# A change to a kernel

A Trainium2 kernel in Tile. Each change is traced through the code before it is run; then its result is given, and at the end why.

## The inputs

From the reference program:

~~~python
D_MODEL = 1024
BATCH = 1
SEQ = 1024
DEPTH = 1
GM_WIDTH = D_MODEL
GM_GROUPS = 8
GM_GROUP_DIM = GM_WIDTH // GM_GROUPS
GM_CHUNK = 128
SSM_D_INNER = 2 * D_MODEL
SSM_HEAD_DIM = 64
SSM_HEADS = SSM_D_INNER // SSM_HEAD_DIM
SSM_GROUPS = 8
SSM_HEADS_PER_GROUP = SSM_HEADS // SSM_GROUPS
SSM_STATE = 128
SSM_CONV = 4
SSM_CHUNK = 128
SSM_CONV_DIM = SSM_D_INNER + 2 * SSM_GROUPS * SSM_STATE
N_BRANCH = 2
SPLITS = (
    GM_WIDTH,
    2 * GM_WIDTH,
    3 * GM_WIDTH,
    3 * GM_WIDTH + SSM_D_INNER,
    3 * GM_WIDTH + SSM_D_INNER + SSM_CONV_DIM,
    3 * GM_WIDTH + SSM_D_INNER + SSM_CONV_DIM + SSM_HEADS,
    3 * GM_WIDTH + SSM_D_INNER + SSM_CONV_DIM + SSM_HEADS + D_MODEL,
)
N_IN = 3 * GM_WIDTH + SSM_D_INNER + SSM_CONV_DIM + SSM_HEADS + N_BRANCH * D_MODEL
EPS = 1e-6
kernel_name = "hybrid_gmlp_ssd_gated_merge"
_drawn_inputs = setup_inputs
def setup_inputs(seed: int = 0) -> dict:
    key = jax.random.key(seed)
    ks = jax.random.split(key, 24)
    nrm = jax.random.normal
    L, D = DEPTH, D_MODEL
    dt0 = jnp.exp(jax.random.uniform(ks[10], (L, SSM_HEADS), minval=np.log(1e-3), maxval=np.log(1e-1)))
    return {
        "x": nrm(ks[0], (BATCH, SEQ, D), jnp.float32),
        "c": nrm(ks[1], (BATCH, D), jnp.float32),
        "ada_w": nrm(ks[2], (L, D, 3 * D), jnp.float32) * D ** -0.5,
        "ada_b": 0.01 * nrm(ks[3], (L, 3 * D), jnp.float32),
        "norm_w": 1.0 + 0.1 * nrm(ks[4], (L, D), jnp.float32),
        "w_in": nrm(ks[5], (L, D, N_IN), jnp.float32) * D ** -0.5,
        "gm_ln_w": 1.0 + 0.1 * nrm(ks[6], (L, GM_WIDTH), jnp.float32),
        "gm_ln_b": 0.01 * nrm(ks[7], (L, GM_WIDTH), jnp.float32),
        "gm_ws": nrm(ks[8], (L, GM_GROUPS, GM_CHUNK, GM_CHUNK), jnp.float32) * GM_CHUNK ** -0.5,
        "gm_bs": 1.0 + 0.1 * nrm(ks[9], (L, GM_GROUPS, GM_CHUNK), jnp.float32),
        "conv_w": nrm(ks[11], (L, SSM_CONV, SSM_CONV_DIM), jnp.float32) * SSM_CONV ** -0.5,
        "conv_b": 0.01 * nrm(ks[12], (L, SSM_CONV_DIM), jnp.float32),
        "dt_bias": dt0 + jnp.log(-jnp.expm1(-dt0)),
        "a_log": jnp.log(jax.random.uniform(ks[13], (L, SSM_HEADS), minval=1.0, maxval=16.0)),
        "d_skip": 1.0 + 0.1 * nrm(ks[14], (L, SSM_HEADS), jnp.float32),
        "ssm_norm_w": 1.0 + 0.1 * nrm(ks[15], (L, SSM_D_INNER), jnp.float32),
        "w_proj_a": nrm(ks[16], (L, GM_WIDTH, D), jnp.float32) * GM_WIDTH ** -0.5,
        "w_proj_b": nrm(ks[17], (L, SSM_D_INNER, D), jnp.float32) * SSM_D_INNER ** -0.5,
        "w_out": nrm(ks[18], (L, D, D), jnp.float32) * D ** -0.5,
        "final_norm_w": 1.0 + 0.1 * nrm(ks[19], (D,), jnp.float32),
    }
def setup_inputs(seed=0):
    import zlib
    import numpy as np
    out = dict(_drawn_inputs(seed))
    spreads = {}
    factors = {'ada_b': 5.493,
     'gm_ln_w': 3.422,
     'gm_ln_b': 39.527,
     'conv_b': 24.003,
     'd_skip': 20.294,
     'gm_bs': 2.72}
    for name, (base, spread) in spreads.items():
        noise = np.random.default_rng([zlib.crc32(name.encode()), seed]).standard_normal(out[name].shape)
        drawn = base * np.exp(spread * noise) if base else spread * noise
        out[name] = __import__('jax').numpy.asarray(drawn.astype(out[name].dtype))
    for name, factor in factors.items():
        out[name] = (out[name] * factor).astype(out[name].dtype)
    return out
~~~

## The kernel

This version passes the check below. Parts that the changes do not touch are left out, as marked.

~~~python
from contextlib import ExitStack
import concourse.bass as bass
import concourse.tile as tile
from concourse import mybir
from concourse._compat import with_exitstack
from concourse.masks import make_identity
F32 = mybir.dt.float32
F32R = mybir.dt.float32r
I32 = mybir.dt.int32
AF = mybir.ActivationFunctionType
ALU = mybir.AluOpType
PSUM = bass.MemoryType.PSUM
DRAM = bass.MemoryType.DRAM
P = 128
D = 1024
S = 1024
KT = D // P
NCH = S // P
NG = 8
HPG = 4
NH = 32
HD = 64
EPS = 1e-6
COL_U, COL_V, COL_ZG = 0, 1024, 2048
COL_Z = 3072
COL_XBC = 5120
COL_DT = 9216
COL_GA, COL_GB = 9248, 10272
@with_exitstack
def hybrid_kernel(
    ctx: ExitStack,
    tc: tile.TileContext,
    x, c, ada_w, ada_b, norm_w, w_in, gm_ln_w, gm_ln_b, gm_ws, gm_bs, conv_w, conv_b,
    dt_bias, a_log, d_skip, ssm_norm_w, w_proj_a, w_proj_b, w_out, final_norm_w,
    out,
):
    nc = tc.nc
    V, A, G, PE = nc.vector, nc.scalar, nc.gpsimd, nc.tensor
    ctx.enter_context(nc.allow_non_contiguous_dma(reason="small parameter vectors"))
    x, out = x[0], out[0]
    ada_w, w_in, gm_ws, gm_bs = ada_w[0], w_in[0], gm_ws[0], gm_bs[0]
    w_proj_a, w_proj_b, w_out = w_proj_a[0], w_proj_b[0], w_out[0]
    dram = ctx.enter_context(tc.tile_pool(name="dram", bufs=1, space=DRAM))
    def dt_(shape, name):
        return dram.tile(shape, F32, name=name, tag=name)
    acs_d = dt_([NG, 4, HPG, 256], "acs_d")
    rs_d = [dt_([1, S], f"rs_d{g}") for g in range(NG)]
    v_d = dt_([NG, P, NCH * P], "v_d")
    ya_d = [dt_([P, S], f"ya_d{g}") for g in range(NG)]
    mt_d = [dt_([P, S], f"mt_d{g}") for g in range(NG)]
    yb_d = [dt_([P, S], f"yb_d{n}") for n in range(2 * NG)]
    wo_d = [dt_([P, D], f"wo_d{k}") for k in range(KT)]
    th_d = dt_([2 * D, S], "th_d")
    s_d = [dt_([P, 4, 6, 256], f"s_d{g}") for g in range(NG)]
    const = ctx.enter_context(tc.tile_pool(name="const", bufs=1))
    def cst(shape, name, dt=F32):
        return const.tile(shape, dt, name=name, tag=name)
    pin = tc.keep_in_program_order
    def mm(acc, l, r, first=True, last=True):
        pin(PE.matmul(acc, l, r, start=first, stop=last))
    def tp(dst, src, idn):
        pin(PE.transpose(dst, src, idn))
    def f32(t):
        return t.bitcast(F32)
    def load(dst, src):
        pin(nc.sync.dma_start(dst, src))
    def store(dst, src):
        nc.scalar.dma_start(dst, src)
    ident = cst([P, P], "ident")
    make_identity(nc, ident)
    ones = cst([P, P], "ones")
    G.memset(ones, 1.0)
    tri = cst([P, P], "tri")
    G.affine_select(out=tri, in_=ones, compare_op=ALU.is_ge, fill=0.0, base=0,
                    pattern=[[1, P]], channel_multiplier=-1)
    nhalf = cst([P, NCH], "nhalf")
    V.memset(nhalf, -0.5)
    def rsqrt(dst, v, tmp):
        V.tensor_scalar(dst.bitcast(I32), v.bitcast(I32), -0.5, float(0x5F3759DF),
                        op0=ALU.mult, op1=ALU.add)
        for _ in range(3):
            V.tensor_mul(tmp, dst, dst)
            V.scalar_tensor_tensor(tmp, tmp, -0.5, v, op0=ALU.mult, op1=ALU.mult)
            V.scalar_tensor_tensor(dst, tmp, 1.5, dst, op0=ALU.add, op1=ALU.mult)
    par = cst([P, P], "par")
    par2 = cst([P, P], "par2")
    cwt = cst([P, P], "cwt")
    dtb = cst([P, NH], "dtb")
    abc = cst([P, NH], "abc")
    dskt = cst([P, 16], "dskt")
    dsk = cst([P, NH], "dsk")
    sc = cst([P, KT], "sc")
    dthq = cst([P, NCH * NH], "dthq")
    dde = cst([P, NCH * NH], "dde")
    nacs = cst([P, NCH * NH], "nacs")
    cd = cst([P, NCH * NH], "cd")
    ssq = cst([P, NG * NCH], "ssq")
    conv_wt = cwt.rearrange("p (k i) -> p k i", k=4)
    conv_bt = par2[:, 0:32]
    snw = par2[:, 32:48]
    lnw = par2[:, 48:56]
    lnb = par2[:, 56:64]
    hpool = tc.tile_pool(name="hpool", bufs=1, reuse_waits="tile")
    hp = hpool.__enter__()
    BN = ("b11", "t2", "t3", "t1", "t4", "b21", "b22")
    bop = {}
    for nm in BN:
        bop[nm] = [[hp.tile([P, 512], F32R, name=f"{nm}{v}{k}", tag=f"{nm}{v}{k}") for k in range(4)] for v in "hl"]
    KS = (0, 4, 1, 5, 2, 6, 3, 7)
    W0 = 288
    NB0 = 3
    ps0 = tc.tile_pool(name="ps0", bufs=1, space=PSUM)
    psum0 = ps0.__enter__()
    def ax(name, tag="pm"):
        return psum0.tile([P, 512], F32, name=name, tag=tag, bufs=1)
    with tc.tile_pool(name="p0", bufs=1, reuse_waits="tile") as p0:
        pxs = {(0, 0): ax("px0_0", "px")}
        pp = ax("pp")
        accw = [psum0.tile([P, 1024], F32, name=f"acc{i}", tag=f"acc{i}") for i in range(NB0)]
        accs = [[t[:, 0:512], t[:, 512:1024]] for t in accw]
        xt = [p0.tile([P, D], F32, name=f"x{t}", tag=f"x{t}") for t in range(NCH)]
        aw, wk = {}, {}
        pms, mds, hhs = {}, {}, {}
        def aw_tile(n):
            return p0.tile([P, KT, 2, P], F32, name=f"aw{n}", tag="aw", bufs=2)
        def hf_tile(k, h):
            return p0.tile([P, 512], F32, name=f"hf{k}_{h}", tag="hf", bufs=8)
        aw[0] = aw_tile(0)
        hfs = {(0, 0): hf_tile(0, 0)}
        pk = p0.tile([P, P], F32, name="pk", tag="pk")
        V.memset(pk, 0.0)
        scz = p0.tile([P, KT, 32], F32, name="scz", tag="scz")
        V.memset(scz, 0.0)
        pkb = p0.tile([P, 2, P], F32, name="pkb", tag="pkb")
        V.memset(pkb[:, 0], 0.0)
        at = 0
        for src, n in [(c, 8), (norm_w, 8), (ada_b, 24)]:
            load(pk[at : at + n, :], src[0].rearrange("(r q) -> r q", q=P))
            at += n
        def load_aw(n):
            k = KS[n]
            if n:
                aw[n] = aw_tile(n)
            for j in range(2):
                load(aw[n][:, :, j, :],
                     ada_w[:, j * D + k * P : j * D + (k + 1) * P].rearrange("(k p) c -> p k c", p=P))
        def load_w0(n):
            k = KS[n]
            raw = p0.tile([P, W0], F32, name=f"w0r{n}", tag="w0r", bufs=2)
            hi = p0.tile([P, W0], F32R, name=f"w0h{n}", tag="w0h", bufs=2)
            lo = p0.tile([P, W0], F32R, name=f"w0l{n}", tag="w0l", bufs=2)
            load(raw, w_in[k * P : (k + 1) * P, COL_DT : COL_DT + W0])
            wk[n] = (raw, hi, lo)
        def split_w0(n):
            raw, hi, lo = wk[n]
            pin(A.copy(hi, raw))
            pin(V.tensor_sub(lo, raw, f32(hi)))
        def load_x(ts):
            for t in ts:
                load(xt[t], x[t * P : (t + 1) * P, :])
        load_x(range(4))
        load_aw(0)
        load_w0(0)
        load_x(range(4, NCH))
        load_aw(1)
        load_w0(1)
        at = 0
        for src, n in [(conv_b, 32), (ssm_norm_w, 16), (gm_ln_w, 8), (gm_ln_b, 8)]:
            load(pkb[at : at + n, 0], src[0].rearrange("(r q) -> r q", q=P))
            at += n
        load(pkb[:, 1], conv_w[0].rearrange("k (i q) -> (k i) q", q=P))
        tp(pp[:, 0:P], pk, ident)
        pin(V.tensor_copy(par, pp[:, 0:P]))
        pin(V.tensor_scalar_add(par[:, 24:32], par[:, 24:32], 1.0))
        pin(A.activation(sc, par[:, 0:8], AF.Tanh, scale=0.5))
        pin(V.scalar_tensor_tensor(sc, sc, 1.0, par[:, 0:8], op0=ALU.add, op1=ALU.mult))
        pin(V.tensor_scalar_mul(sc, sc, 0.5))
        pin(V.tensor_copy(scz[:, :, 0:1], sc.unsqueeze(2)))
        def matvec(n):
            pms[n] = pm = ax(f"pm{n}")
            for i in range(KT):
                q = i % 4
                mm(pm[32 * q : 32 * q + 32, 0:256], scz[:, i, :], aw[n][:, i].rearrange("p j c -> p (j c)"),
                   i < 4, i >= 4)
            row = p0.tile([P, 256], F32, name=f"row{n}", tag="row", bufs=2)
            pin(V.tensor_copy(row, pm[:, 0:256]) if n == 0 else A.copy(row, pm[:, 0:256]))
            mds[n] = row
        def modulation(n):
            k, pm, row = KS[n], pms[n], mds[n]
            for j in range(2):
                mm(pm[:, 256 + j : 257 + j], row[:, j * P : (j + 1) * P], ones[:, 0:1])
            md = p0.tile([P, 2], F32, name=f"md{n}", tag="md", bufs=3)
            pin(V.tensor_add(md[:, 0:1], pm[:, 256:257], par[:, 16 + k : 17 + k]))
            pin(V.scalar_tensor_tensor(md[:, 1:2], pm[:, 257:258], par[:, 24 + k : 25 + k], par[:, 8 + k : 9 + k],
                                       op0=ALU.add, op1=ALU.mult))
            mds[n] = md
        def transposes(n, h):
            k = KS[n]
            px = pxs[n, h] if n + h == 0 else ax(f"px{n}_{h}", "px")
            for i in range(4):
                tp(px[:, i * P : (i + 1) * P], xt[4 * h + i][:, k * P : (k + 1) * P], ident)
            pxs[n, h] = px
        def rows_of_h(n, h):
            k, md, px = KS[n], mds[n], pxs[n, h]
            if k < 4 and h:
                hh = p0.tile([P, 512], F32R, name=f"b12h{k}", tag="b12h", bufs=2)
                hl = p0.tile([P, 512], F32R, name=f"b12l{k}", tag="b12l", bufs=2)
            else:
                nm = ("b11" if k < 4 else ("b21", "b22")[h])
                hh, hl = bop[nm][0][k % 4], bop[nm][1][k % 4]
            if n + h:
                hfs[k, h] = hf_tile(k, h)
            hf = hfs[k, h]
            if n + h:
                pin(A.activation(hf, px, AF.Identity, scale=md[:, 1:2], bias=md[:, 0:1]))
            else:
                pin(V.tensor_scalar(hf, px, md[:, 1:2], md[:, 0:1], op0=ALU.mult, op1=ALU.add))
            pin(V.tensor_copy(hh, hf))
            pin(V.tensor_sub(hl, hf, f32(hh)))
            hhs[n, h] = (hh, hl)
        def t_split(nm, k, t, eng):
            hi, lo = bop[nm][0][k], bop[nm][1][k]
            pin(A.copy(hi, t))
            pin(eng.tensor_sub(lo, t, f32(hi)))
        def t_first(k):
            b11, b12 = hfs[k, 0], hfs[k, 1]
            pin(V.tensor_sub(b11, b12, b11))
            t_split("t1", k, b11, G if k == 3 else V)
        def t_second(k):
            b11, b12, b22 = hfs[k, 0], hfs[k, 1], hfs[k + 4, 1]
            pin(V.tensor_sub(b12, b22, b12))
            pin(V.tensor_sub(b22, b22, b11))
        def t_third(k):
            b21, b22 = hfs[k + 4, 0], hfs[k + 4, 1]
            pin(V.tensor_sub(b21, b21, b22))
            t_split("t2", k, b22, V)
        def t_parts(k):
            t_split("t3", k, hfs[k, 1], G if k == 3 else V)
            t_split("t4", k, hfs[k + 4, 0], V)
        def first_products(n):
            raw, wh, wl = wk[n]
            for h in halves(n):
                hh, hl = hhs[n, h]
                for lw, r in ((wh, hh), (wl, hh), (wh, hl)):
                    for i, c0 in enumerate((0, 32, 160)):
                        mm(accs[i][h], lw[:, c0 : c0 + P], r, n == 0 and lw is wh and r is hh,
                           n == KT - 1 and r is hl)
                        yield
        def halves(n):
            return (0, 1) if KS[n] < 4 else (1, 0)
        sq0 = p0.tile([P, NCH], F32, name="sq0", tag="sq0")
        rs = p0.tile([P, NCH], F32, name="rs", tag="rs")
        junk = p0.tile([P, D], F32, name="junk", tag="junk")
        def square(t):
            pin(A.activation(junk, xt[t], AF.Square, accum_out=sq0[:, t : t + 1]))
        def factors(b):
            bs = slice(4 * b, 4 * b + 4)
            pin(V.tensor_scalar(sq0[:, bs], sq0[:, bs], 1.0 / D, EPS, op0=ALU.mult, op1=ALU.add))
            pin(G.tensor_tensor(rs[:, bs], sq0[:, bs], nhalf[:, bs], op=ALU.pow))
        def normed(t, half, eng):
            part = xt[t][:, half * 512 : (half + 1) * 512]
            if eng is A:
                pin(A.mul(part, part, rs[:, t : t + 1]))
            else:
                pin(V.tensor_scalar_mul(part, part, rs[:, t : t + 1]))
        for t in range(4):
            square(t)
        factors(0)
        for t in range(4):
            normed(t, 0, V)
        transposes(0, 0)
        split_w0(0)
        for t in range(4):
            normed(t, 1, V)
        matvec(0)
        modulation(0)
        rows_of_h(0, 0)
        for t in range(4, NCH):
            square(t)
        factors(1)
        for half in range(2):
            for t in range(4, NCH):
                normed(t, half, A if t > 5 else V)
        split_w0(1)
        def prepare(n):
            if n == 1:
                return {
                    9: lambda: (transposes(0, 1), matvec(1), rows_of_h(0, 1)),
                    12: lambda: (transposes(1, 1), modulation(1), rows_of_h(1, 1)),
                    16: lambda: (transposes(1, 0), rows_of_h(1, 0)),
                }
            a, b = halves(n)
            return {
                1: lambda: matvec(n),
                3: lambda: transposes(n, a),
                5: lambda: (modulation(n), rows_of_h(n, a)),
                11: lambda: (transposes(n, b), rows_of_h(n, b)),
            }
        def small_parameters():
            pp = ax("pp1")
            for i in range(2):
                tp(pp[:, i * P : (i + 1) * P], pkb[:, i], ident)
            for i in range(2):
                pin(V.tensor_copy((par2, cwt)[i], pp[:, i * P : (i + 1) * P]))
            pin(V.tensor_scalar_mul(snw, snw, 0.5))
            for hh in range(2):
                part = slice(hh * HD, (hh + 1) * HD)
                pin(V.tensor_scalar_mul(dskt[part, :], dsk.rearrange("p (i h) -> p i h", h=2)[part, :, hh], 0.5))
        for n in range(KT):
            k = KS[n]
            todo = prepare(n + 1) if n + 1 < KT else {}
            for at, _ in enumerate(first_products(n), 1):
                if at == 1 and n + 2 < KT:
                    load_aw(n + 2)
                    load_w0(n + 2)
                if at == 1 and n == 1:
                    load(dtb, dt_bias.to_broadcast([P, NH]))
                    load(abc, a_log.to_broadcast([P, NH]))
                    load(dsk, d_skip.to_broadcast([P, NH]))
                if at == (2 if n == KT - 1 else 7) and k >= 4:
                    t_third(k - 4)
                if at == (2 if n == KT - 1 else 13) and k >= 4:
                    t_parts(k - 4)
                if at == 7 and n and k < 4:
                    t_first(k)
                if at in todo:
                    todo[at]()
                if at == 17 and n == 0:
                    t_first(k)
                if k < 4 and at == (18 if n == 0 else 9 if n == KT - 2 else 13):
                    t_second(k)
                if at == 2 and 0 < n < KT - 1:
                    split_w0(n + 1)
                if n == 4 and at == 8:
                    small_parameters()
    wpool = tc.tile_pool(name="wpool", bufs=1, reuse_waits="tile")
    wp = wpool.__enter__()
    wspool = tc.tile_pool(name="wspool", bufs=1, reuse_waits="tile")
    wsp = wspool.__enter__()
    w4pool = tc.tile_pool(name="w4pool", bufs=1, side="right", reuse_waits="tile")
    w4p = w4pool.__enter__()
    gmpool = tc.tile_pool(name="gmpool", bufs=1, side="right", reuse_waits="tile")
    gm = gmpool.__enter__()
    w4 = [w4p, 6]
    def wide(name, dt=F32):
        return w4[0].tile([P, S], dt, name=name, tag="w4", bufs=w4[1])
    dtt = gm.tile([P, S], F32, name="dtt", tag="dtt")
    def first_blocks():
        for h in range(2):
            V.tensor_copy(dtt[0:NH, h * 512 : (h + 1) * 512], accs[0][h][0:NH, :])
        for i in (1, 2):
            sg = wide(f"sg{i}")
            for h in range(2):
                pin(A.activation(sg[:, h * 512 : (h + 1) * 512], accs[i][h], AF.Tanh, scale=0.5))
            store(th_d[(i - 1) * P : i * P, :], sg)
    def bank(name):
        return psum.tile([P, 512], F32, name=name, tag="bk", bufs=8)
    tasks = []
    slot = [0]
    def later(delay, f, *a):
        tasks.append((slot[0] + delay, f, a))
    def run_tasks():
        slot[0] += 1
        due = [t for t in tasks if t[0] <= slot[0]]
        for t in due:
            tasks.remove(t)
            t[1](*t[2])
    def wt(name, tag, bufs, dt=F32R):
        return (wsp if tag == "ws" else wp).tile([P, 512], dt, name=name, tag=tag, bufs=bufs)
    def split(name, t, keep):
        hi, lo = wt(f"{name}h", "wh", 8), wt(f"{name}l", "wl", 8)
        keep(A.copy(hi, t))
        keep(V.tensor_sub(lo, t, f32(hi)))
        return hi, lo
    def pair_weights(name, c1, c2, pinned=False):
        a = {}
        for nm, col, k0 in (("11", c1, 0), ("21", c2, 0), ("22", c2, 4), ("12", c1, 4)):
            a[nm] = t = wt(f"a{nm}{name}", "ws", 8, F32)
            load(t.rearrange("p (k c) -> p k c", k=4),
                 w_in[k0 * P : (k0 + 4) * P, col : col + P].rearrange("(k p) c -> p k c", p=P))
        s1, s2, s4 = (wt(f"s{i}{name}", "ws", 8, F32) for i in (1, 2, 4))
        s3 = a["21"]
        keep = pin if pinned else lambda i: i
        G.tensor_add(s1, s3, a["22"])
        G.tensor_sub(s2, s1, a["11"])
        G.tensor_sub(s3, a["11"], s3)
        G.tensor_sub(s4, a["12"], s2)
        ops = {}
        for nm, t in (("p1", a["11"]), ("p6", s2), ("p7", s3), ("p5", s1), ("p4", a["22"]), ("p2", a["12"]),
                      ("p3", s4)):
            ops[nm] = split(f"{nm}{name}", t, keep)
            if pinned and nm == "p1":
                first_blocks()
                keep = lambda i: i
        return ops
    def product(ps, l, bn, first=True):
        (lh, ll), (rh, rl) = l, bop[bn]
        for n, (lw, r) in enumerate(((lh, rh), (lh, rl), (ll, rh))):
            for k in range(4):
                pin(PE.matmul(ps, lw[:, k * P : (k + 1) * P], r[k], start=first and n + k == 0,
                              stop=n == 2 and k == 3, skip_group_check=not first))
        run_tasks()
    def pair(name, ops, done2, done1, after=lambda n: None):
        pa, pb, pe, pc, pd = (bank(f"{n}{name}") for n in "abecd")
        product(pa, ops["p1"], "b11")
        c1 = wide(f"c1{name}")
        u2 = c1[:, 512:1024]
        with tc.high_priority():
            A.copy(u2, pa)
        after(0)
        product(pb, ops["p6"], "t2")
        with tc.high_priority():
            V.tensor_add(u2, u2, pb)
        after(1)
        c2 = wide(f"c2{name}")
        product(pe, ops["p7"], "t3")
        u3 = c2[:, 0:512]
        with tc.high_priority():
            V.tensor_add(u3, u2, pe)
        after(2)
        product(pc, ops["p5"], "t1")
        with tc.high_priority():
            V.tensor_add(c2[:, 512:1024], u3, pc)
        after(3)
        product(pd, ops["p4"], "t4")
        with tc.high_priority():
            V.tensor_add(u3, u3, pd)
        after(4)
        done2(c2)
        product(pa, ops["p2"], "b21", False)
        with tc.high_priority():
            A.copy(c1[:, 0:512], pa)
        product(pc, ops["p3"], "b22", False)
        with tc.high_priority():
            V.tensor_add(u2, u2, pc)
        done1(c1)
    wst = gm.tile([P, NG, P], F32, name="wst", tag="wst")
    bsb = gm.tile([P, D], F32, name="bsb", tag="bsb")
    bst = gm.tile([P, NCH, NG, 6], F32, name="bst", tag="bst")
    mv = gm.tile([P, NCH, 2], F32, name="mv", tag="mv")
    vr = gm.tile([P, 3, NCH], F32, name="vr", tag="vr")
    def dt_part1():
        n = NCH * NH
        v3 = lambda t: t.rearrange("p (a b) -> p a b", a=NCH)
        bc = lambda t: t.unsqueeze(1).to_broadcast([P, NCH, NH])
        sm1 = wide("sm1").rearrange("p (a n) -> p a n", a=4)
        sm2 = wide("sm2").rearrange("p (a n) -> p a n", a=4)
        e, q, pl, dtr = (sm1[:, i] for i in range(4))
        dth, adt = sm2[:, 0], sm2[:, 1]
        pt = bank("pdtt")
        for ch in range(NCH):
            tp(pt[:, ch * NH : (ch + 1) * NH], dtt[0:NH, ch * P : (ch + 1) * P], ident[0:NH, 0:NH])
        V.tensor_tensor(v3(dtr), v3(pt[:, 0:n]), bc(dtb), op=ALU.add)
        V.scalar_tensor_tensor(e, dtr, -1.0, dtr, op0=ALU.mult, op1=ALU.max)
        A.activation(e, e, AF.Exp, scale=-1.0)
        later(2, dt_part1b, e, q, pl, dtr, dth, adt)
    def dt_part1b(e, q, pl, dtr, dth, adt):
        V.tensor_scalar_add(q, e, 2.0)
        V.reciprocal(q, q)
        V.tensor_mul(e, e, q)
        V.tensor_mul(q, e, e)
        V.tensor_scalar_mul(pl, q, 1.0 / 19)
        later(2, dt_part1c, e, q, pl, dtr, dth, adt, (17, 15, 13, 11))
    def dt_part1c(e, q, pl, dtr, dth, adt, ms):
        for m in ms:
            V.scalar_tensor_tensor(pl, pl, 1.0 / m, q, op0=ALU.add, op1=ALU.mult)
        if ms[-1] == 11:
            later(2, dt_part1c, e, q, pl, dtr, dth, adt, (9, 7, 5, 3))
        else:
            later(2, dt_part1d, e, pl, dtr, dth, adt)
    def dt_part1d(e, pl, dtr, dth, adt):
        v3 = lambda t: t.rearrange("p (a b) -> p a b", a=NCH)
        bc = lambda t: t.unsqueeze(1).to_broadcast([P, NCH, NH])
        V.scalar_tensor_tensor(pl, pl, 1.0, e, op0=ALU.add, op1=ALU.mult)
        V.tensor_scalar(dtr, dtr, 0.0, 0.5, op0=ALU.max, op1=ALU.mult)
        V.tensor_add(dth, dtr, pl)
        pin(A.activation(abc, abc, AF.Exp))
        pin(V.tensor_scalar_mul(abc, abc, -2.0))
        V.tensor_mul(v3(adt), v3(dth), bc(abc))
        V.tensor_scalar_mul(dthq, dth, 0.25)
        later(4, dt_part2, dth, adt)
    def dt_part2(dth, adt):
        n = NCH * NH
        pa = bank("pacs")
        mm(pa[:, 0:n], tri, adt)
        mm(pa[:, n : 2 * n], ones, adt)
        V.tensor_scalar_mul(nacs, pa[:, 0:n], -1.0)
        A.activation(cd, pa[:, n : 2 * n], AF.Exp)
        V.tensor_add(dde, pa[:, n : 2 * n], nacs)
        A.activation(dde, dde, AF.Exp)
        V.tensor_mul(dde, dde, dthq)
        later(3, dt_part3)
    def dt_part3():
        act = wide("act")[0:NH, :]
        for q in range(2):
            pt = bank(f"pact{q}")
            for i in range(4):
                ch = q * 4 + i
                tp(pt[0:NH, i * P : (i + 1) * P], nacs[:, ch * NH : (ch + 1) * NH], ident)
            V.tensor_scalar_mul(act[:, q * 512 : (q + 1) * 512], pt[0:NH, :], -1.0)
        for g in range(NG):
            store(acs_d[g].rearrange("s h t -> h s t"),
                  act[HPG * g : HPG * (g + 1), :].rearrange("h (s t) -> h s t", s=4))
    def mix_weights():
        load(bsb, gm_bs.rearrange("g t -> (g t)").unsqueeze(0).to_broadcast([P, D]))
        wsn = wide("wsn").rearrange("p (g s) -> p g s", g=NG)
        load(wsn, gm_ws.rearrange("g t s -> t g s"))
        G.affine_select(out=wsn, in_=wsn, compare_op=ALU.is_ge, fill=0.0, base=0,
                        pattern=[[0, NG], [-1, P]], channel_multiplier=1)
        later(4, mix_weights2, wsn)
    def mix_weights2(wsn):
        for q in range(2):
            pw = bank(f"pw{q}")
            for i in range(4):
                tp(pw[:, i * P : (i + 1) * P], wsn[:, q * 4 + i, :], ident)
            V.tensor_copy(wst[:, q * 4 : q * 4 + 4, :], pw.rearrange("p (a b) -> p a b", a=4))
        later(3, mix_weights3)
    def mix_weights3():
        for q in range(2):
            pr = bank(f"prs{q}")
            mm(pr, ones, wst[:, q * 4 : q * 4 + 4, :].rearrange("p a b -> p (a b)"))
            for i in range(4):
                g = q * 4 + i
                gs = slice(g * P, (g + 1) * P)
                V.scalar_tensor_tensor(bsb[:, gs], pr[:, i * P : (i + 1) * P], lnb[:, g : g + 1], bsb[:, gs],
                                       op0=ALU.mult, op1=ALU.add)
    gacc = [None]
    def gate_part(ks):
# ... lines 529 to 537 left out
        if ks[-1] == KT - 1:
            gb = gm.tile([P, D], F32, name="gb", tag="bsb")
            load(gb, ada_b[:, 2048:3072].to_broadcast([P, D]))
            later(3, gate_part2, gb)
    def gate_part2(gb):
        for n in range(2):
            pg = bank(f"pg{n}")
            ns = slice(n * 512, (n + 1) * 512)
            mm(pg, ones, gacc[0][:, ns])
            V.tensor_add(gb[:, ns], pg, gb[:, ns])
        V.tensor_scalar_mul(gb, gb, 0.5)
        for k in range(KT):
            later(7 + 11 * k, gated_weights, gb, k)
    def gated_weights(gb, k):
        w = wide(f"wog{k}")
        load(w, w_out[k * P : (k + 1) * P, :])
        G.tensor_mul(w, w, gb)
        store(wo_d[k], w)
    def v_done(g):
        def done(cv):
            A.activation(cv, cv, AF.Gelu_apprx_tanh)
            vn = wide(f"vn{g}")
            later(2, v_natural, g, cv, vn, 0)
            later(3, v_natural, g, cv, vn, 1)
        return done
    def v_natural(g, cv, vn, q):
        pt = bank(f"pv{g}_{q}")
        for i in range(4):
            ch = 4 * q + i
            tp(pt[:, i * P : (i + 1) * P], cv[:, ch * P : (ch + 1) * P], ident)
        for i in range(4):
            V.bn_stats(bst[:, 4 * q + i, g, :], pt[:, i * P : (i + 1) * P])
        A.copy(vn[:, q * 512 : (q + 1) * 512], pt)
        if q:
            store(v_d[g], vn)
    def v_stats():
        for ch in range(NCH):
            V.bn_aggr(mv[:, ch, :], bst[:, ch])
        V.tensor_scalar_add(vr[:, 0, :], mv[:, :, 1], EPS)
        rsqrt(vr[:, 1, :], vr[:, 0, :], vr[:, 2, :])
    vns = {}
    def mix_load(g):
        vns[g] = vn = wide(f"vm{g}")
        load(vn, v_d[g])
        for ch in range(NCH):
            cs = slice(ch * P, (ch + 1) * P)
            V.tensor_scalar(vn[:, cs], vn[:, cs], mv[:, ch, 0:1], vr[:, 1, ch : ch + 1],
                            op0=ALU.subtract, op1=ALU.mult)
    def mix(g):
# ... lines 587 to 589 left out
        for q in range(2):
            pm = bank(f"mix{g}_{q}")
            for i in range(4):
                ch = 4 * q + i
                mm(pm[:, i * P : (i + 1) * P], vn[:, ch * P : (ch + 1) * P], wst[:, g, :])
            V.scalar_tensor_tensor(
                ya[:, q * 512 : (q + 1) * 512].rearrange("p (a b) -> p a b", a=4),
# ... lines 597 to 599 left out
    def zg_done(g):
        def done(cz):
            th = wide(f"tz{g}")
            A.activation(th, cz, AF.Tanh, scale=0.5)
            V.scalar_tensor_tensor(cz, th, 1.0, cz, op0=ALU.add, op1=ALU.mult)
            V.scalar_tensor_tensor(vns[g], cz, 0.5, vns[g], op0=ALU.mult, op1=ALU.mult)
        return done
    def u_done(g):
        def done(cu):
            A.activation(cu, cu, AF.Gelu_apprx_tanh)
            G.tensor_mul(cu, cu, vns[g])
            store(ya_d[g], cu)
        return done
    def conv_done(i, g, r):
        def done(cc):
            ac = wide(f"ac{i}")
            A.activation(ac, cc, AF.Identity, scale=conv_wt[:, 3, i : i + 1], bias=conv_bt[:, i : i + 1])
            for s in (1, 2, 3):
                V.scalar_tensor_tensor(ac[:, s:], cc[:, : S - s], conv_wt[:, 3 - s, i : i + 1], ac[:, s:],
                                       op0=ALU.mult, op1=ALU.add)
            A.activation(cc, ac, AF.Tanh, scale=0.5)
            V.scalar_tensor_tensor(ac, cc, 1.0, ac, op0=ALU.add, op1=ALU.mult)
            store(s_d[g][:, :, r, :], ac.rearrange("p (s t) -> p s t", s=4))
        return done
    def z_done(g, j):
        def done(cz):
            th = wide(f"tz{g}_{j}")
            A.activation(th, cz, AF.Tanh, scale=0.5)
            V.scalar_tensor_tensor(cz, th, 1.0, cz, op0=ALU.add, op1=ALU.mult)
            store(s_d[g][:, :, 4 + j, :], cz.rearrange("p (s t) -> p s t", s=4))
        return done
    def gate_done(i):
        def done(cg):
            A.activation(cg, cg, AF.Tanh, scale=0.5)
            store(th_d[i * P : (i + 1) * P, :], cg)
        return done
    def gcol(i):
        return (COL_GA if i < 8 else COL_GB) + (i % 8) * P
# ... lines 638 to 661 left out
        for _ in range(take if convs or len(light) < 3 else len(light)):
# ... lines 663 to 665 left out
    def fac(t, g, s):
        return t.rearrange("p (c h) -> p c h", h=NH)[:, 2 * s : 2 * s + 2, HPG * g : HPG * (g + 1)]
    NSET = 5
    nstep, nst = [0], [0]
    class Group:
        def __init__(self, g):
            self.g, self.pre, self.st, self.yz, self.y = g, {}, None, {}, {}
        def fetch(self, s):
# ... lines 674 to 677 left out
            dcy = pool.tile([P, HPG, 2, P], F32, name=f"dcy{nm}", tag="dcy", bufs=b)
            load(dcy.rearrange("p h i l -> p (h i l)"),
                 acs_d[g, s].rearrange("h t -> (h t)").unsqueeze(0).to_broadcast([P, HPG * 256]))
            sl = pool.tile([P, 6, 256], F32, name=f"sl{nm}", tag="sl", bufs=b)
            load(sl, s_d[g][:, s])
            if n < 2:
                ea = p2r.tile([P, 2, 256], F32, name=f"ea{nm}", tag="ea", bufs=2)
# ... lines 685 to 700 left out
        def prep(self, s):
# ... lines 702 to 704 left out
            for i in range(2):
                tsl = slice(i * P, (i + 1) * P)
                mm(pc[:, i * P : (i + 1) * P], sl[:, 1, tsl], sl[:, 0, tsl])
                tp(pc[:, 256 + i * P : 256 + (i + 1) * P], sl[:, 1, tsl], ident)
                tp(px[:, i * 256 : i * 256 + P], sl[:, 2, tsl], ident)
                tp(px[:, i * 256 + P : i * 256 + 256], sl[:, 3, tsl], ident)
            x4 = px.rearrange("p (i h w) -> p i h w", i=2, h=HPG)
            xs = []
            for v, f in (("xd", dthq), ("xe", dde)):
                t = p2x.tile([P, 512], F32, name=f"{v}{nm}", tag=v, bufs=3)
# ... lines 715 to 719 left out
            bn = p2x.tile([P, 256], F32, name=f"bn{nm}", tag="bn", bufs=3)
            A.copy(bn, pc[:, 256:512])
            self.pre[s] = (sl, dcy, bn, xs[0], xs[1], ea)
        def front(self, s):
            g, nm = self.g, f"{self.g}_{s}"
            sl, dcy, bn, xd, xe, ea = self.pre[s]
            v3 = lambda t: t.rearrange("p (h w) -> p h w", h=HPG)
            yi = bank(f"yi{nm}")
            for i in range(2):
                for h in range(HPG):
                    j, hh = h // 2, h % 2
                    mm(yi[hh * HD : (hh + 1) * HD, j * 256 + i * P : j * 256 + (i + 1) * P],
                       xd[:, i * 256 + h * HD : i * 256 + (h + 1) * HD], dcy[:, h, i, :])
            sp = bank(f"sp{nm}")
            self.y[s] = yi
            self.sts = [self.st]
            for i in range(2 if s < NCH // 2 - 1 else 1):
                mm(sp[:, i * 256 : (i + 1) * 256], bn[:, i * P : (i + 1) * P], xe[:, i * 256 : (i + 1) * 256])
            for i in range(2 if s < NCH // 2 - 1 else 1):
                pool, tag, b = st_r[nst[0] % 4 if nst[0] % 4 < 3 else 2]
                nst[0] += 1
                s2 = pool.tile([P, 512 if pool is hp else 256], F32, name=f"st{nm}_{i}", tag=tag, bufs=b)[:, 0:256]
# ... lines 742 to 749 left out
        def back(self, s):
            sl = self.pre[s][0]
            yn = bank(f"yn{self.g}_{s}")
            for i in range(2):
                if self.sts[i] is not None:
                    for j in range(2):
                        mm(yn[:, j * 256 + i * P : j * 256 + (i + 1) * P], self.sts[i][:, j * P : (j + 1) * P],
                           sl[:, 0, i * P : (i + 1) * P])
            self.evacuate(s, self.y.pop(s), yn)
            if s % 2:
                self.post(s // 2)
        def evacuate(self, s, yi, yn):
            g, nm = self.g, f"{self.g}_{s}"
            sl, ea = self.pre[s][0], self.pre[s][5]
            if s % 2 == 0:
                self.yz[s // 2] = p2r.tile([P, 2, 512], F32, name=f"yz{nm}", tag="w4", bufs=4)
# ... lines 766 to 775 left out
        def post(self, q):
            g = self.g
            for j in range(2):
                store(yb_d[2 * g + j][:, q * 512 : (q + 1) * 512], self.yz[q][:, j])
            yz = self.yz[q]
            if g < NG - 2 or q == 0:
                later(5, self.squares, yz, [yz[:, j] for j in range(2)])
                later(12, self.post2, q, yz[:, 0])
            else:
                sq = [turn(r, f"sq{g}", F32) for r in (y1_r, ym_r)]
                later(1, self.squares, yz, sq)
                later(8, self.post2, q, sq[0])
        def squares(self, yz, sq):
            for j in range(2):
                A.activation(sq[j], yz[:, j], AF.Square)
            G.tensor_add(sq[0], sq[0], sq[1])
        def post2(self, q, sq):
            g = self.g
            pq = bank(f"pq{g}_{q}")
            for i in range(4):
                mm(pq[:, i : i + 1], sq[:, i * P : (i + 1) * P], ones[:, 0:1])
            V.tensor_scalar(ssq[:, g * NCH + q * 4 : g * NCH + q * 4 + 4], pq[:, 0:4], 1.0 / 1024, EPS,
                            op0=ALU.mult, op1=ALU.add)
            if q == 1:
                c8 = slice(g * NCH, (g + 1) * NCH)
                G.tensor_tensor(ssq[:, c8], ssq[:, c8], nhalf, op=ALU.pow)
                if g < NG - 2:
                    later(8, self.post3)
        def post3(self):
            g = self.g
            pr = rows_bank[0](f"pr{g}")
            tp(pr[0:NCH, 0:P], ssq[:, g * NCH : (g + 1) * NCH], ident)
            row = (cwt, tri)[g % 2][0:NCH, :]
            V.tensor_copy(row, pr[0:NCH, 0:P])
            store(rs_d[g].rearrange("o (c p) -> (o c) p", p=P), row)
# ... lines 811 to 814 left out
    def fetch(n):
        while done_f[0] < min(n, len(order)):
            g, s = order[done_f[0]]
            groups[g].fetch(s)
            done_f[0] += 1
    def decays(n):
        while done_d[0] < min(n, len(order)):
            g, s = order[done_d[0]]
            groups[g].decay(s)
            done_d[0] += 1
    def start_ssd():
        fetch(2)
        for n in range(2):
            later(3, decays, n + 1)
            g, s = order[n]
            later(9 + n, groups[g].prep, s)
    def stats():
        v_stats()
        mix_load(0)
# ... lines 834 to 839 left out
    def take(name, tag=None, dt=F32R):
        return hp.tile([P, 512], dt, name=name, tag=tag or room.pop(0))
    def ring(n):
        return [room.pop(0) for _ in range(n)], [0]
    def turn(r, name, dt=F32R):
        tags, at = r
        at[0] += 1
        return take(name, tags[(at[0] - 1) % len(tags)], dt)
    def ya_load(k):
        yh, yl = ([take(f"y{v}{k}{i}") for i in range(2)] for v in "hl")
        for i in range(2):
            load(f32(yl[i]), ya_d[k][:, i * 512 : (i + 1) * 512])
        ya_raw[k] = yh, yl
    def ya_operand(k):
        yh, yl = ya_raw[k]
        for i in range(2):
            A.copy(yh[i], f32(yl[i]))
            (V if (k + i) % 2 else G).tensor_sub(yl[i], f32(yl[i]), f32(yh[i]))
        yas.append((yh, yl))
    war_r, wah_r, wal_r = [], [], []
    def wa_load(dd):
        war[dd] = []
        for i in range(2):
            wr = turn(war_r[0], f"wa{dd}_{i}", F32)
            load(wr.rearrange("p (k c) -> p k c", k=4),
                 w_proj_a[i * 512 : (i + 1) * 512, dd * P : (dd + 1) * P].rearrange("(k p) c -> p k c", p=P))
            war[dd].append(wr)
    def wa_block(dd):
        was[dd] = []
        for i, wr in enumerate(war.pop(dd)):
            wh, wl = turn(wah_r[0], f"wah{dd}_{i}"), turn(wal_r[0], f"wal{dd}_{i}")
            A.copy(wh, wr)
            V.tensor_sub(wl, wr, f32(wh))
            was[dd].append((wh, wl))
# ... lines 874 to 892 left out
    held = []
    ops = pair_weights(*todo[0][:3], pinned=True)
    ps0.__exit__(None, None, None)
    ps1 = tc.tile_pool(name="ps1", bufs=1, space=PSUM, reuse_waits="tile")
    psum = ps1.__enter__()
    p2r = None
    for n, (name, _, _, d1, d2, g) in enumerate(todo):
        if n == 4:
            later(5, stats)
        if n == len(jobs):
# ... lines 903 to 906 left out
            p2rpool = tc.tile_pool(name="p2r", bufs=1, side="right", reuse_waits="tile")
# ... lines 908 to 911 left out
        if n + 2 == len(todo):
            wspool.__exit__(None, None, None)
            p2xpool = tc.tile_pool(name="p2x", bufs=1, side="right", reuse_waits="tile")
# ... lines 915 to 920 left out
        if n + 1 == len(todo):
            pair(name, ops, lambda t: held.append((d2, t)), lambda t: held.append((d1, t)), beside)
        else:
            pair(name, ops, d2, d1)
        ops = nxt
    wpool.__exit__(None, None, None)
    p2qpool = tc.tile_pool(name="p2q", bufs=1, side="right", reuse_waits="tile")
    p2q = p2qpool.__enter__()
    def proj_a():
        for dd in range(KT):
# ... lines 931 to 938 left out
            for k in range(KT):
# ... lines 940 to 942 left out
                for n, (lw, r) in enumerate(((wh, yh), (wh, yl), (wl, yh))):
                    for h in range(2):
                        mm(pms[h], lw[:, ks], r[h], k + n == 0, k == KT - 1 and n == 2)
                    yield
                if k == KT // 2 - 1 and dd + 1 < KT:
                    wa_block(dd + 1)
            keep = pin if dd == KT - 1 else lambda i: i
            for h in range(2):
                keep(V.scalar_tensor_tensor(ths[h], ths[h], 1.0, pms[h], op0=ALU.add, op1=ALU.mult))
# ... lines 952 to 969 left out
    def draw(n):
        for _ in range(n):
            next(fill, None)
    def item(f, s):
        with tc.high_priority():
            f(s)
        run_tasks()
# ... lines 977 to 990 left out
    p4apool = tc.tile_pool(name="p4a", bufs=1, side="right", reuse_waits="tile")
    p4a = p4apool.__enter__()
    y9 = [None]
    def y8(name, odd):
        return (y9[0] if odd else p4a).tile([P, S], F32R, name=name, tag="y8", bufs=8)
    rb = [None]
    def tg_tile(name):
        return p4a.tile([P, S], F32, name=name, tag="tg", bufs=4)
    def operand_load(pn, i):
        n = pn * 4 + i
        yh, yl = [y8(f"y{v}{n}", pn % 2) for v in "hl"]
        yr = p4a.tile([P, S], F32, name=f"yrb{n}", tag="yr", bufs=3)
        load(yr, yb_d[n])
        if n % 2 == 0:
            rb[0] = p4a.tile([P, S], F32, name=f"rb{n}", tag="rb", bufs=2)
            load(rb[0], rs_d[n // 2].to_broadcast([P, S]))
        return n, yh, yl, yr, rb[0]
    def operand_parts(n, yh, yl, yr, rb):
        keep = pin if n < 4 else lambda i: i
        keep(V.scalar_tensor_tensor(yr, yr, snw[:, n : n + 1], rb, op0=ALU.mult, op1=ALU.mult))
        keep(A.copy(yh, yr))
        keep(V.tensor_sub(yl, yr, f32(yh)))
        return yh, yl
    def operand(pn, i):
        return operand_parts(*operand_load(pn, i))
    def wblock(pn, dd):
        wr = p4a.tile([P, 512], F32, name=f"wbr{pn}_{dd}", tag="wbr", bufs=3)
        hi = p4a.tile([P, 512], F32R, name=f"wbh{pn}_{dd}", tag="wbh", bufs=3)
        lo = p4a.tile([P, 512], F32R, name=f"wbl{pn}_{dd}", tag="wbl", bufs=3)
        load(wr.rearrange("p (k c) -> p k c", k=4),
             w_proj_b[pn * 512 : (pn + 1) * 512, dd * P : (dd + 1) * P].rearrange("(k p) c -> p k c", p=P))
        A.copy(hi, wr)
        G.tensor_sub(lo, wr, f32(hi))
        return hi, lo
    seq = [(pn, dd) for pn in range(4) for dd in range(KT)]
    wbs, tgs = {}, {}
    def ask(i):
        if i < len(seq):
            wbs[i] = wblock(*seq[i])
        if 0 < i <= len(seq):
            pn, dd = seq[i - 1]
            tgs[i - 1] = tg_first.pop() if i == 1 else tg_tile(f"tg{pn}_{dd}")
            load(tgs[i - 1], th_d[(KT + dd) * P : (KT + dd + 1) * P, :])
# ... lines 1034 to 1038 left out
    for _ in fill:
# ... lines 1040 to 1045 left out
    ps3 = ctx.enter_context(tc.tile_pool(name="ps3", bufs=1, space=PSUM, reuse_waits="tile"))
    def pj_tile(name):
        return ps3.tile([P, 1024], F32, name=name, tag="pj", bufs=2)
    def one(name):
        return ps3.tile([P, 512], F32, name=name, tag="one", bufs=4)
    y_tile = tr_tile = one
    with tc.tile_pool(name="p4", bufs=1, reuse_waits="tile") as p4:
        y9[0] = p4
        def mtile(name, dt=F32):
            return p4.tile([P, S], dt, name=name, tag="m", bufs=17)
# ... lines 1056 to 1058 left out
        def out_weights(ks):
            for k in ks:
                wr = p4a.tile([P, D], F32, name=f"wor{k}", tag="yr", bufs=3)
                load(wr, wo_d[k])
                wh = y8(f"woh{k}", k >= 4)
                wl = y8(f"wol{k}", k >= 4)
                A.copy(wh, wr)
                G.tensor_sub(wl, wr, f32(wh))
                wo.append((wh, wl))
        for pn in range(4):
            yhl = nxt
            for dd in range(KT):
# ... lines 1071 to 1080 left out
                for k in range(4):
                    ks = slice(k * P, (k + 1) * P)
                    rh, rl = yhl[k]
                    for m, (lw, r) in enumerate(((wh, rh), (wh, rl), (wl, rh))):
                        for h in range(2):
                            hs = slice(h * 512, (h + 1) * 512)
                            mm(ps[:, hs], lw[:, ks], r[:, hs], k + m == 0, k == 3 and m == 2)
                if dd == 1 and pn < 3:
                    nxt = []
# ... lines 1090 to 1102 left out
        fnw = p4a.tile([P, D], F32, name="fnw", tag="rb", bufs=2)
        load(fnw, final_norm_w.unsqueeze(0).to_broadcast([P, D]))
        def inv_root(sq):
            y, t, v = sq[:, 2:3], sq[:, 3:4], sq[:, 1:2]
            V.tensor_scalar(t, sq[:, 0:1], 1.0 / D, EPS, op0=ALU.mult, op1=ALU.add)
            V.tensor_scalar(y.bitcast(I32), t.bitcast(I32), -0.5, float(0x5F3759DF), op0=ALU.mult, op1=ALU.add)
            V.tensor_scalar_mul(v, t, -0.5)
            for _ in range(3):
                V.scalar_tensor_tensor(t, y, y, v, op0=ALU.mult, op1=ALU.mult)
                V.scalar_tensor_tensor(y, t, 1.5, y, op0=ALU.add, op1=ALU.mult)
            return y
        def out_product(ps, t, k, cs):
            tsl = slice(t * P, (t + 1) * P)
            for a, b in ((0, 0), (0, 1), (1, 0)):
                mm(ps, mhl[k][a][:, tsl], wo[k][b][:, cs], k + a + b == 0, k == KT - 1 and a == 1)
        xrs = {}
        def ask_x(t):
            xrs[t] = tg_tile(f"xr{t}")
            load(xrs[t], x[t * P : (t + 1) * P, :])
# ... lines 1122 to 1129 left out
        for t in range(NCH):
# ... lines 1131 to 1135 left out
            sq = p4.tile([P, 4], F32, name=f"sq{t}", tag="sq", bufs=2)
            last = t == NCH - 1
            if last:
                py = [f(f"po{t}_{h}") for h, f in enumerate((y_tile, y_tile, tr_tile))]
                pieces = [(py[0], 0, 512), (py[1][:, 0:256], 512, 256), (py[2][:, 0:256], 768, 256)]
                part = p4.tile([P, 4], F32, name="part", tag="part")
# ... lines 1142 to 1166 left out
_INS = ["x", "c", "ada_w", "ada_b", "norm_w", "w_in", "gm_ln_w", "gm_ln_b", "gm_ws", "gm_bs", "conv_w", "conv_b",
        "dt_bias", "a_log", "d_skip", "ssm_norm_w", "w_proj_a", "w_proj_b", "w_out", "final_norm_w"]
_OUTS = [((1, 1024, 1024), "float32")]
def kernel(**inputs):
# ... lines 1171 to 1177 left out
    for name in _INS:
        a = _np.ascontiguousarray(inputs[name])
        arrays[f"in_{name}_dram"] = a
        args.append(nc.dram_tensor(f"in_{name}_dram", a.shape, _mybir.dt.from_np(a.dtype), kind="ExternalInput").ap())
    for i, (shape, dtype) in enumerate(_OUTS):
        dt = _mybir.dt.from_np(_np.dtype(dtype))
        args.append(nc.dram_tensor(f"out_{i}_dram", shape, dt, kind="ExternalOutput").ap())
# ... lines 1185 to 1190 left out
~~~

## The check

Each version is built for the chip and then run in the instruction-level simulator with its race detector on. The run must end, and the outputs must be finite and agree with the reference within bounds. A version can fail by a data race, a semaphore race, a deadlock, NaN or inf, wrong values, a read of memory that it has not written, or a refusal by the build. The simulator fills memory that was never written with NaN and refuses most reads of bytes that still belong to an earlier tile. Tile gives a tile its slot at its first write; tiles of one tag take their slots in the order in which the code first writes them, while other ready work may be reordered; a deadlock over slots is found when the kernel is built. The race detector takes semaphore waits and drains, with what follows from them, as order. Queue order serves between TensorE's matmuls and transposes, except in the row-tile case below; on another engine it does not order a compute instruction's write after an earlier compute instruction's read, whatever the distance. It also counts as data races, when nothing orders them, two engines on one PSUM bank and 32-partition quadrant, reads included; two matmuls from different row tiles of one tiling mode into one bank and quadrant; and two Pool instructions in which different Q7 cores both read or both write the same 16 partitions, the cores being counted from each operand's start partition. A wait on an engine's compute instruction covers its earlier compute instructions. Most reads of SBUF or PSUM bytes last written under another tensor's name are refused, padding included.

## Change 1, to the kernel above

~~~diff
--- before.py
+++ after.py
@@ -169,8 +169,12 @@
             load(pkb[at : at + n, 0], src[0].rearrange("(r q) -> r q", q=P))
             at += n
         load(pkb[:, 1], conv_w[0].rearrange("k (i q) -> (k i) q", q=P))
+        def warm(n):
+            for _ in range(n):
+                mm(pp[:, 256 : 256 + P], ident, ones)
         tp(pp[:, 0:P], pk, ident)
         pin(V.tensor_copy(par, pp[:, 0:P]))
+        warm(36)
         pin(V.tensor_scalar_add(par[:, 24:32], par[:, 24:32], 1.0))
         pin(A.activation(sc, par[:, 0:8], AF.Tanh, scale=0.5))
         pin(V.scalar_tensor_tensor(sc, sc, 1.0, par[:, 0:8], op0=ALU.add, op1=ALU.mult))
@@ -273,7 +277,9 @@
         for t in range(4):
             normed(t, 1, V)
         matvec(0)
+        warm(3)
         modulation(0)
+        warm(8)
         rows_of_h(0, 0)
         for t in range(4, NCH):
             square(t)
@@ -285,7 +291,7 @@
         def prepare(n):
             if n == 1:
                 return {
-                    9: lambda: (transposes(0, 1), matvec(1), rows_of_h(0, 1)),
+                    9: lambda: (transposes(0, 1), rows_of_h(0, 1), matvec(1)),
                     12: lambda: (transposes(1, 1), modulation(1), rows_of_h(1, 1)),
                     16: lambda: (transposes(1, 0), rows_of_h(1, 0)),
                 }
~~~

### Trace

1. The hunks in order.
 - Hunk 1 defines `warm(n)`, which issues n matmuls of `ident` against `ones` into `pp[:, 256:384]` through `mm`. It calls `warm(36)` between the copy `V.tensor_copy(par, pp[:, 0:P])` and the `par` and `sc` work. It touches PSUM tile `pp`, tag "pm".
 - Hunk 2 adds `warm(3)` after `matvec(0)` and `warm(8)` after `modulation(0)`, on the same tile.
 - Hunk 3 swaps `matvec(1)` and `rows_of_h(0, 1)` in the todo at position 9. It touches "row", "hf", the px bank, and "pm" for pm1.

2. Operands of `warm`. `ident` and `ones` are [128,128] F32 const tiles, written by `make_identity(nc, ident)` and `G.memset(ones, 1.0)`, and both feed existing TensorE instructions. The output is 128 fp32 columns, 256 to 383, of a [P, 512] F32 tile: 2 KiB, one bank, and 128 columns is under 512. This is legal. Nothing reads those columns, so their values do not matter.

3. Does `warm(36)` disturb `par`? Its matmuls carry start=True, which by the Trainium skill (PSUM page) clears written-bits over the bank but not data. The transpose result in columns 0 to 127 is data, read by VectorE and not accumulated onto afterwards. The first warm matmul shares the bank with that VectorE read. Tile tracks accesses by bank within a tensor and orders two engines on it, so the matmul waits for the copy. Nothing fails here.

4. Which slot does `pp` hold, and for how long? `pp = ax("pp")`, and `ax` is `psum0.tile([P, 512], F32, name=name, tag=tag, bufs=1)` with the default tag "pm". So "pm" has exactly one slot. The rest of PSUM is taken: three `acc` tiles of 1024 fp32 are 6 banks, "px" is 1, "pm" is 1, which makes 8. The first write of `pp` is `tp(pp[:, 0:P], pk, ident)`; it takes the slot there.

5. Who takes that slot next? `matvec(0)` runs `pms[n] = pm = ax(f"pm{n}")`, giving pm0 with tag "pm". Its first write is the matmul for i = 0 into `pm[0:32, 0:256]`. It needs the only slot, so `pp` must have been released. A release depends on all accessors of the tile. Before the change the accessors were the one transpose and the one copy to `par`, both ahead of `matvec(0)`, so the slot came free in time.

6. Which accessors does `pp` have now? The transpose, the copy, 36 matmuls from `warm(36)`, 3 from `warm(3)` and 8 from `warm(8)`. Is the `pp` in `warm` rebound to something newer by then? `small_parameters` assigns `pp = ax("pp1")`, but as a local of that function; `warm` closes over the outer `pp`, which the printed lines assign once. So all 47 matmuls name the first tile. The 36 precede `matvec(0)`; the other 11 follow it in the code.

7. Could the scheduler hoist the 11 ahead of pm0's first write? `mm` is `pin(PE.matmul(acc, l, r, start=first, stop=last))`, with `pin = tc.keep_in_program_order`. matvec's matmuls are pinned by the same `mm`. Program order on TensorE is therefore: transposes(0,0), 8 matvec matmuls, 3 warm matmuls, 2 modulation matmuls, 8 warm matmuls. The last 11 must come after pm0's matmuls.

8. The chain closes. pm0's matmul i = 0 waits for the release of `pp`; the release waits for the last `warm(8)` matmul; that matmul is pinned behind `warm(3)`, which is pinned behind matvec's matmul i = 0. `modulation(0)` also needs pm0 through `pms[n]` and its own columns 256 and 257, so it cannot break the cycle. No spare slot exists with `bufs=1`. This is a slot cycle, met while the schedule is being built and independent of timing.

9. Hunk 3. At position 9 of n = 0, `rows_of_h(0, 1)` reads `mds[0]`, set to `md` by `modulation(0)` long before, and `pxs[0, 1]`, set by the `transposes(0, 1)` just ahead. `matvec(1)` sets `mds[1]` and `pms[1]`, which `modulation(1)` reads at position 12. k = KS[0] = 0 with h = 1 takes the b12h and b12l tiles, untouched by matvec. The two calls share no tile, so the swap is harmless.

10. Weighing. The operand, bank-ordering and swap questions closed at steps 2, 3 and 9. The one fault is the late use of `pp` after `pm0` claims the single "pm" slot; it holds on every schedule because of the pins. The forecast is a deadlock over slots, reported by the build before any simulated instruction.

Verdict before the run: it deadlocks (chance of passing: 4 in 100).

### Result

The version deadlocked.

~~~text
DeadlockException: Deadlock detected!
Tile aw2_371 (needed by I-372, InstDMACopy from kernel.py::66) is waiting for a slot of tag 'aw' of pool 'p0' (bufs=2); all of that tag's slots are held by aw0_221, aw1_246.
Tile pm0_324 (needed by I-325, InstMatmult from kernel.py::60) is waiting for a slot of tag 'pm' of pool 'ps0' (bufs=1); all of that tag's slots are held by pp_209.
If the tiles on a line above must be live at the same time, raise bufs= for their tag or give some of them another tag.
  line 1191, in kernel: with _tile.TileContext(nc, schedule_with_timeline_sim=True) as tc:
~~~

## Trying a fix

Steps 6 to 8 found it: pm0_324's first matmul, I-325, waits for the one "pm" slot that pp_209 keeps for `warm(3)` and `warm(8)`; aw2_371 merely queues behind the stalled matvec. `warm` needs a live tile outside "pm": an accumulator bank, later overwritten from the start.

~~~diff
--- before.py
+++ after.py
@@ -172,5 +172,5 @@
         def warm(n):
             for _ in range(n):
-                mm(pp[:, 256 : 256 + P], ident, ones)
+                mm(accs[2][1][:, 0:P], ident, ones)
         tp(pp[:, 0:P], pk, ident)
         pin(V.tensor_copy(par, pp[:, 0:P]))
~~~

`pp` is again released after its copy to `par`, so pm0 gets the slot before `matvec(0)`. `acc2` has its own tag and a single tile, so no slot or bank is added. All 47 warm matmuls precede the n = 0 product that writes `accs[2][1]` with start=True over all 512 columns, and pins keep that order. Nothing reads the bank earlier. The remaining risk is a second fault the deadlock hid, which the swap is unlikely to bring. Chance of passing: 93 in 100.

The patched version passed the check.

The run confirms that the slot cycle is gone and that the swap in `prepare` passes beside it; the swap had no run alone, and the patched version was not run on a chip. The patch cures the fault: all 47 warm matmuls stay at their places. It gives up no hunk, and `warm(36)` no longer shares a bank with the read into `par`. By the same reading other `accs` halves would serve, but none was run. One sentence of the try is loose: pm0 takes the slot at its first write, which is the first matmul of `matvec(0)`, and not before it.

## Why change 1 failed

The rule is Tile's: a slot is taken at a tile's first write and passes on only after the last access of the tile that holds it. Under one-slot tag "pm" that hand-over has to fit the pinned TensorE order. Before the change `pp` ended at its copy into `par`, ahead of `matvec(0)`, which kept these lines safe.

On a chip. The build stops while the instructions are being ordered, so no program exists and nothing reaches a chip.

The trace in hindsight. Steps 4 to 8 decided it, and their chain holds. The last sentence of step 7 goes too far: `warm(3)` comes after the matmuls of `matvec(0)` but before the two of `modulation(0)`, which also write pm0. The cycle needs only the first matmul of `matvec(0)`. The counts hold too: 6 + 1 + 1 = 8 banks, 36 + 3 + 8 = 47 warm matmuls, 11 of them late, 8 in matvec and 2 in modulation. The trace did not follow the stall on to aw0 and aw2, the first wait that the message lists; that wait is a consequence of the cycle and not part of it. The swap in `prepare`, closed in step 9, does not appear in the message and remains in the patched version.

To carry over. When a change adds a later use of a tile, count the slots of its tag and the tiles of that tag that are first written in between. If one of them needs the slot that the tile still holds, check whether pinned order or a dependence puts the new use behind that first write. With a single slot one such tile is enough.
